# A change to a kernel

A Trainium2 kernel in Tile. Each change is traced through the code before it is run; then its result is given, and at the end why.

## The inputs

From the reference program:

~~~python
D_MODEL = 1024
BATCH = 1
SEQ = 512
DEPTH = 1
GRID_W = 64
HEAD_DIM = 64
A_HEADS = D_MODEL // (2 * HEAD_DIM)
A_KV_HEADS = A_HEADS // 4
A_WINDOW = 128
A_BLOCK = 128
B_HEADS = D_MODEL // (2 * HEAD_DIM)
B_KH_MAX = 8
B_KW = 16
D_FF = 4 * D_MODEL
EPS = 1e-6
A_WIDTH = A_HEADS * HEAD_DIM
A_KV_WIDTH = A_KV_HEADS * HEAD_DIM
B_WIDTH = B_HEADS * HEAD_DIM
IN_WIDTH = A_WIDTH + 2 * A_KV_WIDTH + 3 * B_WIDTH + 2 * D_MODEL
DEPTH_2 = 2
N_Q_HEADS = 8
N_KV_HEADS = 2
GQA_GROUP = N_Q_HEADS // N_KV_HEADS
ATTN_WIDTH = N_Q_HEADS * HEAD_DIM
KV_WIDTH = N_KV_HEADS * HEAD_DIM
N_CONV_GROUPS = 8
CONV_WIDTH = N_CONV_GROUPS * HEAD_DIM
MIX_WIDTH = ATTN_WIDTH + CONV_WIDTH
CONV_K = 3
WINDOW = 128
BLOCK = 128
D_FF_2 = 2816
NORM_EPS = 1e-6
Q_END = ATTN_WIDTH
K_END = Q_END + KV_WIDTH
V_END = K_END + KV_WIDTH
CB_END = V_END + CONV_WIDTH
CC_END = CB_END + CONV_WIDTH
CH_END = CC_END + CONV_WIDTH
IN_WIDTH_2 = CH_END
_drawn_inputs = setup_inputs
def setup_inputs(seed=0):
    out = dict(first_inputs(seed))
    for name, value in second_inputs(seed + 1).items():
        if name != "x":
            out[name + "_2"] = value
    return out
def setup_inputs(seed=0):
    import zlib
    import numpy as np
    out = dict(_drawn_inputs(seed))
    spreads = {}
    factors = {'norm_mix': 5.75,
     'b_gate': 21.407,
     'sink': 8.0,
     'rpb': 4.143,
     'attn_sink_2': 3.43,
     'norm_mlp': 6.297}
    for name, (base, spread) in spreads.items():
        noise = np.random.default_rng([zlib.crc32(name.encode()), seed]).standard_normal(out[name].shape)
        drawn = base * np.exp(spread * noise) if base else spread * noise
        out[name] = __import__('jax').numpy.asarray(drawn.astype(out[name].dtype))
    for name, factor in factors.items():
        out[name] = (out[name] * factor).astype(out[name].dtype)
    return out
~~~

## The kernel

This version passes the check below. Parts that the changes do not touch are left out, as marked.

~~~python
from contextlib import ExitStack
import numpy as np
import concourse.bass as bass
import concourse.tile as tile
from concourse import mybir
from concourse._compat import with_exitstack
F32 = mybir.dt.float32
F32R = mybir.dt.float32r
AF = mybir.ActivationFunctionType
ALU = mybir.AluOpType
PSUM = bass.MemoryType.PSUM
P = 128
S = 512
H = S // 2
D = 1024
KC = D // P
HD = 64
EPS = 1e-6
BIG = 1.0e30
QS = HD ** -0.5
UNIT = 1024
RAW_BUFS = 5
RING = 7
AHEAD = 5
TR_LAG = 2
VEC_NAMES = [("norm_mix", 0), ("norm_mlp", 0), ("norm_final", None),
             ("ffn1_norm_2", 0), ("ffn1_norm_2", 1), ("mix_norm_2", 0), ("mix_norm_2", 1),
             ("ffn2_norm_2", 0), ("ffn2_norm_2", 1), ("final_norm_2", None)]
VEC = {v: i for i, v in enumerate(VEC_NAMES)}
V_BG = 8 * len(VEC_NAMES)
V_CV = V_BG + 16
V_N = V_CV + 24
PRODUCTS = (1, 2, 6, 7, 5, 4, 3)
MIX1_HEAD = [("qa", 0), ("ka",), ("va",)]
FILL_AB = [("qa", 1), ("ga", 0), ("ga", 1), ("qa", 2), ("ga", 2), ("qa", 3), ("ga", 3), ("ga", 4),
# ... lines 36 to 38 left out
GB_ORDER = []
# ... lines 40 to 43 left out
FILL_C = [("q", 1), ("cc", 0), ("ch", 0), ("q", 2), ("cb", 0), ("cc", 1), ("q", 3), ("ch", 1), ("cb", 1)]
FILL_C += [(t, c) for c in (2, 3) for t in ("cc", "ch", "cb")]
def cut(sizes):
    ends = np.cumsum(sizes)
    return [list(range(e - n, e)) for e, n in zip(ends, sizes)]
SLICES1 = cut([4, 4, 6, 6, 6, 6])
SLICES2 = cut([4, 6, 6, 6])
def ffn_order(slices, pairs):
    steps = []
    first = pairs(slices[0])
    a, b = first[0], first[1]
    steps += [("P", a, 1), ("P", b, 1), ("P", a, 2), ("P", b, 2), ("norm", 0), ("P", a, 6), ("P", a, 7), ("norm", 1)]
    steps += [("P", a, p) for p in PRODUCTS[4:]] + [("P", b, p) for p in PRODUCTS[2:]]
    steps += [("P", p, k) for p in first[2:] for k in PRODUCTS]
    for s in range(1, len(slices)):
        ps = pairs(slices[s])
        atoms = [("D", s - 1, n, part) for n in range(KC) for part in range(2)]
        places, done = 3 * len(ps), 0
        for i, p in enumerate(ps):
            for j, group in enumerate(((1, 2), (6, 7), (5, 4))):
                steps += [("P", p, k) for k in group]
                upto = len(atoms) * (3 * i + j + 1) // places
                steps += atoms[done:upto]
                done = upto
            steps.append(("P", p, 3))
    s = len(slices) - 1
    for g in (range(0, 3), range(3, 6), range(6, 8)):
        steps += [("D", s, n, part) for part in range(2) for n in g]
    return steps
def pairs1(ms):
    return [ms[i] for i in range(0, len(ms), 2)]
def pairs2(ms):
    return list(ms)
def _two_heads(base, c):
    a = np.arange(HD)
    return np.concatenate([base + HD * c + a, base + HD * (c + 4) + a])
def _block(base, c):
    return base + P * c + np.arange(P)
def weight_plan():
# ... lines 83 to 85 left out
    items, blocks = [], {}
    def tile_(key, arr, layer, r, c, parts=(0, 1)):
        blocks[key] = (arr, layer, r, [c])
        items.extend((key, p) for p in parts)
    for key in MIX1_HEAD + FILL_AB + GB_ORDER:
# ... lines 91 to 98 left out
    for n in range(KC):
        tile_(("wo", n), "w_out", 0, rows, _block(0, n))
    def ffn(name, slices, pairs, ups, down, layer):
        for step in ffn_order(slices, pairs):
            if step[0] == "P":
                key = (name, "P", step[1])
                blocks[key] = (None, layer, rows, ups(step[1]))
                items.append((key, step[2]))
            elif step[0] == "D":
                key = (name, "D", step[1], step[2])
                blocks[key] = (down, layer, np.concatenate([_block(0, k) for k in slices[step[1]]]), [_block(0, step[2])])
                items.append((key, step[3]))
# ... lines 111 to 123 left out
    units, where = [], {}
    for key, _ in items:
        if key in where:
# ... lines 127 to 140 left out
    return items, blocks, units, where
def pair_unit(unit, blocks):
    return unit[0][0] in ("w_up", "ffn1_wg_2", "ffn1_wu_2", "ffn2_wg_2", "ffn2_wu_2")
def dist_a():
    d = np.abs(np.arange(P)[:, None] + P - np.arange(3 * P)[None, :]).astype(np.float32)
    return np.where(d <= 128, d, BIG).astype(np.float32)
def dist_c():
    d = np.arange(P)[:, None] + P - np.arange(2 * P)[None, :]
    return np.where((d >= 0) & (d < 128), d, BIG).astype(np.float32)
def mask_b():
    out = np.zeros((P, 2, 48), np.float32)
    for v, i in enumerate((0, 3)):
        c = np.arange(16) + 16 * i
        start = np.clip(c - 8, 0, 48)
        ca = np.arange(48) + 16 * (i - 1)
        ok = (ca[None] >= start[:, None]) & (ca[None] < start[:, None] + 16)
        out[:, v] = np.repeat(np.where(ok, 0.0, -BIG).astype(np.float32), 8, axis=0)
    return out.reshape(P, 2 * 48)
@with_exitstack
def two_blocks(ctx, tc, plan, xT, wstream, vecs, sinks, rpb_g, dists, masks, outT):
    nc = tc.nc
    items, blocks, units, where = plan
    cst = ctx.enter_context(tc.tile_pool(name="cst", bufs=1))
    raw_p = ctx.enter_context(tc.tile_pool(name="raw", bufs=RAW_BUFS))
    wt_p = ctx.enter_context(tc.tile_pool(name="wt", bufs=RING))
    ft_p = ctx.enter_context(tc.tile_pool(name="ft", bufs=5))
    at_p = ctx.enter_context(tc.tile_pool(name="at", bufs=3))
    sm_p = ctx.enter_context(tc.tile_pool(name="sm", bufs=3))
    acc_p = ctx.enter_context(tc.tile_pool(name="acc", bufs=3, space=PSUM))
    y_p = ctx.enter_context(tc.tile_pool(name="yp", bufs=1, space=PSUM))
    sp_p = ctx.enter_context(tc.tile_pool(name="sp", bufs=2, space=PSUM))
    ctx.enter_context(tc.manual_schedule())
    xt = cst.tile([P, KC, S], F32, name="xt")
    x = [xt[:, n, :] for n in range(KC)]
    slot = [cst.tile([P, S], F32R, name=f"r{n}") for n in range(50)]
    pth = cst.tile([P, 768], F32R, name="pth")
    ptl = cst.tile([P, 768], F32R, name="ptl")
    slot += [pth[:, :S], ptl[:, :S]]
    inv = cst.tile([P, S], F32, name="inv")
    inv2 = cst.tile([P, S], F32, name="inv2")
    vec = cst.tile([P, V_N], F32, name="vec")
    ident = cst.tile([P, P], F32, name="ident")
    ones = cst.tile([P, P], F32, name="ones")
    onec = cst.tile([P, 1], F32, name="onec")
    dummy = cst.tile([P, 1], F32, name="dummy")
    epst = cst.tile([P, 1], F32, name="epst")
    dst = cst.tile([P, 640], F32, name="dst")
    msk = cst.tile([P, 2, 48, 1], F32, name="msk")
    snk = cst.tile([P, 3, 8], F32, name="snk")
    nsnk = cst.tile([P, 3, 8], F32, name="nsnk")
    hbg = cst.tile([P, 16], F32, name="hbg")
    gfg = cst.tile([P, KC], F32, name="gfg")
    sqa = inv
    free = list(range(16, 52))
    def take(n, late=False):
        ids = [i for i in free if i >= 28] if late else list(free)
        got = ids[:n]
        assert len(got) == n, "no free slot"
        for i in got:
            free.remove(i)
        return got
    def give(ids):
        free.extend(ids)
        free.sort()
    def pair_of(ids):
        return slot[ids[0]], slot[ids[1]]
    xh = [slot[2 * n] for n in range(KC)]
    xl = [slot[2 * n + 1] for n in range(KC)]
    xop = list(zip(xh, xl))
    xs = []
    for i in range(4):
        s = slot[7 * i:7 * i + 7]
        lo, hi = slice(0, H), slice(H, S)
        xs.append({"b11": (s[0][:, lo], s[1][:, lo]), "t1": (s[0][:, hi], s[1][:, hi]),
                   "b21": (s[2][:, lo], s[3][:, lo]), "b22": (s[2][:, hi], s[3][:, hi]),
                   "t2": (s[4][:, lo], s[5][:, lo]), "t3": (s[4][:, hi], s[5][:, hi]),
                   "t4": (s[6][:, lo], s[6][:, hi]), "slots": s})
    st = {"unit": 0, "split": 0, "next": 0, "off": 0}
    raw, ready, live, sums_of, uses = {}, {}, set(), {}, {}
    for key, _ in items:
        for u, _ in where[key]:
            uses[u] = uses.get(u, 0) + 1
    def load_unit():
        u = st["unit"]
        if u >= len(units):
            return
        st["unit"] += 1
        w = sum(len(b[2]) for b in units[u])
        r = raw_p.tile([P, UNIT], F32, tag="raw", name=f"raw{u}")
        src = wstream[st["off"]: st["off"] + P * w].rearrange("(p f) -> p f", p=P)
        st["off"] += P * w
        nc.sync.dma_start(r[:, :w], src)
        raw[u] = r
    def parts_of(key, part):
        nk = len(blocks[key][2]) // P
        h = nk // 2
        return (0, h) if part == 0 else (h, nk)
    def split_item(idx):
        key, part = items[idx]
        h = wt_p.tile([P, S], F32R, tag="wh", name=f"wh{idx}")
        lo = wt_p.tile([P, S], F32R, tag="wl", name=f"wl{idx}")
        if blocks[key][0] is not None:
            (u, off), = where[key]
            k0, k1 = parts_of(key, part)
            src = raw[u][:, off + P * k0:off + P * k1]
        else:
            ra, rb = raw[where[key][0][0]], raw[where[key][1][0]]
            a11, a12, a21, a22 = ra[:, :S], ra[:, S:], rb[:, :S], rb[:, S:]
            new = sums_of.setdefault(key, {})
            def combine(name, p, q, op):
                new[name] = t = at_p.tile([P, 768], F32, tag="t", name=f"{name}_{idx}")[:, :S]
                nc.vector.tensor_tensor(t, p, q, op)
            if part == 6:
                combine("s1", a21, a22, ALU.add)
                combine("s2", new["s1"], a11, ALU.subtract)
            elif part == 7:
                combine("s3", a11, a21, ALU.subtract)
            elif part == 3:
                combine("s4", a12, new["s2"], ALU.subtract)
            src = {1: a11, 2: a12, 4: a22, 5: new.get("s1"), 6: new.get("s2"), 7: new.get("s3"), 3: new.get("s4")}[part]
        w = src.shape[1]
        nc.scalar.copy(h[:, :w], src)
        nc.vector.tensor_tensor(lo[:, :w], src, h[:, :w].bitcast(F32), ALU.subtract)
        ready[idx] = (h, lo)
        for u, _ in where[key]:
            uses[u] -= 1
            if uses[u] == 0:
                raw.pop(u)
                freed.append(u)
        while freed and min(freed) == st["oldest"]:
            freed.remove(st["oldest"])
            st["oldest"] += 1
            load_unit()
    freed = []
    st["oldest"] = 0
    def split_to(idx):
        oldest = min(live) if live else st["next"]
        idx = min(idx, oldest + RING - 1, len(items) - 1)
        while st["split"] <= idx:
            split_item(st["split"])
            st["split"] += 1
    def item(key, part, ahead=None):
        idx = st["next"]
        assert items[idx] == (key, part), (items[idx], (key, part))
        live.add(idx)
        split_to(idx + (AHEAD if ahead is None else ahead))
        st["next"] += 1
        return idx
    def done(idx):
        live.discard(idx)
        ready.pop(idx)
    class Tile:
        def __init__(self, key, opnd, pool=None):
            self.key, self.opnd, self.n, self.got = key, opnd, 0, {}
            pool, tag = pool or (acc_p, "acc")
            self.ps = pool.tile([P, S], F32, tag=tag, name="_".join(str(k) for k in key).replace("(", "").replace(")", ""))
        def fetch(self, part):
            self.got[part] = item(self.key, part)
        def mm(self, order):
            for kc in order:
                part = 0 if kc < parts_of(self.key, 0)[1] else 1
                for p in range(part + 1):
                    if p not in self.got:
                        self.fetch(p)
                h, lo = ready[self.got[part]]
                k0, k1 = parts_of(self.key, part)
                c = slice((kc - k0) * P, (kc - k0) * P + P)
                hx, lx = self.opnd[kc]
                self.n += 1
                end = self.n == len(self.opnd)
                nc.tensor.matmul(self.ps, h[:, c], hx, start=(self.n == 1), stop=False)
                nc.tensor.matmul(self.ps, h[:, c], lx, start=False, stop=False)
                nc.tensor.matmul(self.ps, lo[:, c], hx, start=False, stop=end)
            if self.n == len(self.opnd):
                for i in self.got.values():
                    done(i)
        def mm_part(self, part):
            k0, k1 = parts_of(self.key, part)
            self.mm(range(k0, k1))
    deferred, evacs = [], []
    def flush():
        todo, deferred[:] = deferred[:], []
        for f in todo:
            f()
    def evacuate():
        todo, evacs[:] = evacs[:], []
        for f in todo:
            f()
    def linear(key, opnd, evac):
        t = Tile(key, opnd)
        t.mm(range(len(opnd)))
        flush()
        evac(t.ps)
    def halves(key, opnd, evac):
        held = {}
        def one():
            held["t"] = Tile(key, opnd)
            held["t"].mm_part(0)
        def two():
            held["t"].mm_part(1)
            flush()
            evacuate()
            evacs.append(lambda: evac(held["t"].ps))
        return [one, two]
    def linear2(keys, opnd, evs, order, late, after=None):
        n_e = len(order) - late
        t0 = Tile(keys[0], opnd)
        t0.mm(order[:n_e])
        t1 = Tile(keys[1], opnd)
        t1.mm(order[:n_e])
        if n_e:
            t0.mm(order[n_e:])
            t1.mm(order[n_e:])
        else:
            for t in (t0, t1):
                t.fetch(0)
                t.fetch(1)
            for kc in order:
                t0.mm([kc])
                t1.mm([kc])
        if after:
            second = after()
            t2 = Tile(keys[2], opnd)
            t2.mm(order[:3])
            second()
            evs[0](t0.ps)
            evs[1](t1.ps)
            t2.mm(order[3:])
            evs[2](t2.ps)
        else:
            evs[0](t0.ps)
            evs[1](t1.ps)
    def ft(name):
        return ft_p.tile([P, S], F32, tag="ft", name=name)
    def big(tag, name):
        return at_p.tile([P, 768], F32, tag=tag, name=name)
    def split_act(src, hi, lo):
        nc.scalar.copy(hi, src)
        nc.vector.tensor_tensor(lo, src, hi.bitcast(F32), ALU.subtract)
    def bank(name, wide=False):
        t = sp_p.tile([P, 1024], F32, tag="sp", name=name)
        return t if wide else t[:, :512]
    def bank_y(name):
        return y_p.tile([P, 512], F32, tag="y", name=name)
    sums, xg = {}, {}
    def squares(n, acc, key, scale=None, adder=None, apart=False):
        sq = acc if n == 0 else ft(f"sq{key}{n}")
        if scale is None:
            nc.scalar.activation(sq, x[n], AF.Square)
        else:
            nc.scalar.activation(sq, x[n], AF.Square, scale=scale)
        def add():
            if n == KC - 1 and apart:
                sums[key] = (acc, sq)
                return
            sums[key] = (acc,)
            if n:
                (adder or nc.vector).tensor_tensor(acc, acc, sq, ALU.add)
        return add
    def prep(n, gcols, adder=None):
        g = gcols[:, n:n + 1]
        add = squares(n, sqa, "a", adder=adder)
        nc.scalar.activation(xh[n], x[n], AF.Copy, scale=g)
        nc.vector.scalar_tensor_tensor(xl[n], x[n], g, xh[n].bitcast(F32), ALU.mult, ALU.subtract)
        add()
    def prep_last(n, gcols):
        add = squares(n, sqa, "a", apart=True)
        nc.scalar.activation(x[n], x[n], AF.Copy, scale=gcols[:, n:n + 1])
        add()
    def prep_pairs(n, gcols, second=None):
        g = gcols[:, n:n + 1]
        d = xs[n % 4]
        s = d["slots"]
        lo, hi = slice(0, H), slice(H, S)
        if n < 4:
            t = big("bias" if n < 3 else "t", f"xg{n}")
            xg[n] = (t[:, 0:H], t[:, 2 * H:])
            nc.scalar.activation(t[:, H:2 * H], x[n][:, lo], AF.Copy, scale=g)
            nc.scalar.activation(t[:, 0:H], x[n][:, hi], AF.Copy, scale=g)
            nc.vector.tensor_tensor(t[:, 2 * H:], t[:, 0:H], t[:, H:2 * H], ALU.subtract)
            nc.scalar.copy(s[0], t[:, H:])
            nc.vector.tensor_tensor(s[1], t[:, H:], s[0].bitcast(F32), ALU.subtract)
            add = squares(n, sqa, "a", None if second is None else second[0][:, n:n + 1])
        else:
            b12, t1 = xg.pop(n - 4)
            b = ft(f"xg{n}")
            nc.scalar.activation(b, x[n], AF.Copy, scale=g)
            nc.scalar.copy(s[2], b)
            t = ft(f"t23_{n}")
            u = ft(f"t4_{n}")
            nc.vector.tensor_tensor(t[:, lo], b[:, hi], t1, ALU.subtract)
            nc.vector.tensor_tensor(t[:, hi], b[:, hi], b12, ALU.subtract)
            nc.vector.tensor_tensor(s[3], b, s[2].bitcast(F32), ALU.subtract)
            nc.scalar.copy(s[4], t)
            nc.vector.tensor_tensor(u[:, lo], b[:, lo], t[:, lo], ALU.subtract)
            add = squares(n, sqa, "a", None if second is None else second[0][:, n:n + 1])
            nc.vector.tensor_tensor(s[5], t, s[4].bitcast(F32), ALU.subtract)
            nc.scalar.copy(s[6][:, lo], u[:, lo])
            nc.vector.tensor_tensor(s[6][:, hi], u[:, lo], s[6][:, lo].bitcast(F32), ALU.subtract)
        add()
        if second is not None:
            squares(n, second[1], "f")()
    def var_of(vp, *keys):
        for m, key in enumerate(keys):
            two = sums.pop(key)
            for i in range(4):
                for j, acc in enumerate(two):
                    nc.tensor.matmul(vp[:, 4 * m + i:4 * m + i + 1], acc[:, P * i:P * i + P], onec,
                                     start=(j == 0), stop=(j == len(two) - 1))
        return vp
    def diagonal(v4):
        dg = ft("dg")
        nc.vector.tensor_tensor(dg.rearrange("p (i t) -> p i t", i=4), ident[:, None, :].to_broadcast([P, 4, P]),
                                v4[:, :, None].to_broadcast([P, 4, P]), ALU.mult)
        return dg
    def spread(dg, sp):
        nc.tensor.matmul(sp, ones, dg, start=True, stop=True)
        return sp
    def make_inv(new_bank=bank, copy=True):
        vp = var_of(new_bank("varp"), "a")
        v4 = sm_p.tile([P, 4], F32, tag="v4", name="v4")
        nc.scalar.activation(v4, vp[:, 0:4], AF.Sqrt, bias=epst)
        nc.vector.reciprocal(v4, v4)
        dg = diagonal(v4)
        def second():
            sp = spread(dg, new_bank("spread"))
            if copy:
                nc.scalar.copy(inv, sp)
            return sp
        return second
    def preload(func):
        nc.scalar.activation(dummy, epst, func)
    def vcols(key):
        o = 8 * VEC[key]
        return vec[:, o:o + 8]
    def make_attention(kind, q, k, v, y, bias_of, sink_idx, band):
        def keys(i):
            return [i + b for b in band if 0 <= i + b < 4]
        state = {}
        def qk(s):
            c, i = divmod(s, 4)
            ks = keys(i)
            n = P * len(ks)
            sp = bank(f"s{kind}{s}", True).rearrange("p (g k) -> p g k", g=2)
            qh, ql = q(c)
            kh, kl = k(c)
# ... lines 487 to 492 left out
            bt = bias_of(c, i)
            t = big("t", f"t{kind}{s}").rearrange("p (g k) -> p g k", g=2)
            mx = sm_p.tile([P, 8], F32, tag="mx", name=f"mx{kind}{s}")
            for g in range(2):
                nc.vector.tensor_tensor_reduce(
                    out=t[:, g, :n], in0=sp[:, g, :n], in1=bt[:, g, :n], scale=1.0, scalar=-3.0e38,
                    op0=ALU.add, op1=ALU.max, accum_out=mx[:, g:g + 1])
            nm = mx[:, 2:4]
            if sink_idx is None:
                nc.vector.tensor_scalar(nm, mx[:, 0:2], -1.0, None, ALU.mult)
            else:
                sv = snk[:, sink_idx, :].rearrange("p (g c) -> p c g", g=2)[:, c, :]
                nsv = nsnk[:, sink_idx, :].rearrange("p (g c) -> p c g", g=2)[:, c, :]
                nc.vector.scalar_tensor_tensor(nm, mx[:, 0:2], -1.0, nsv, ALU.mult, ALU.min)
                nc.vector.tensor_tensor(mx[:, 4:6], nm, sv, ALU.add)
            state[s] = (t, mx, n, ks)
        def soft(s):
            t, mx, n, ks = state[s]
            if sink_idx is not None:
                nc.scalar.activation(mx[:, 6:8], mx[:, 4:6], AF.Exp)
            den = sm_p.tile([P, 4], F32, tag="den", name=f"den{kind}{s}")
            for g in range(2):
                nc.scalar.activation(t[:, g, :n], t[:, g, :n], AF.Exp, bias=mx[:, 2 + g:3 + g],
                                     accum_out=den[:, g:g + 1])
            def rest():
                if sink_idx is not None:
                    nc.vector.tensor_tensor(den[:, 0:2], den[:, 0:2], mx[:, 6:8], ALU.add)
                nc.vector.reciprocal(den[:, 2:4], den[:, 0:2])
                for g in range(2):
                    nc.vector.tensor_scalar(t[:, g, :n], t[:, g, :n], den[:, 2 + g:3 + g], None, ALU.mult)
            return rest
        def tr(s):
            t, mx, n, ks = state[s]
            pp = bank(f"pt{kind}{s}", True)
            pv = pp.rearrange("p (j g q) -> p j g q", g=2, q=P)
            for j in range(len(ks)):
                for g in range(2):
                    nc.tensor.transpose(pv[:, j, g, :], t[:, g, P * j:P * j + P], ident)
            w = 256 * len(ks)
            split_act(pp[:, :w], pth[:, :w], ptl[:, :w])
            state[s] = ks
# ... lines 534 to 554 left out
    def run_attention(steps, fillers, needs, head=1):
        n = len(steps)
        slots = n + TR_LAG + 1
        hold = [50, 51]
        assert all(i in free for i in hold)
# ... lines 560 to 563 left out
        def fill():
            if not parts:
                key, c, make = queue.pop(0)
                fs = make()
                parts.extend((key if i == len(fs) - 1 else None, c / len(fs), f) for i, f in enumerate(fs))
            key, c, f = parts.pop(0)
            cost[0] += c
            f()
            have.add(key)
        def fill_to(share, slack):
            while (queue or parts) and cost[0] < total * share - slack:
                fill()
        for _ in range(2 * head):
# ... lines 577 to 601 left out
        give(hold)
    def scaled(ps, name, scale=1.0):
        t = ft(name)
        if scale == 1.0:
            nc.vector.tensor_tensor(t, ps, inv, ALU.mult)
        else:
            nc.vector.scalar_tensor_tensor(t, ps, scale, inv, ALU.mult, ALU.mult)
        return t
    def scaled_by_columns(ps, name, scale=1.0):
        t = ft(name)
        nc.vector.scalar_tensor_tensor(
            t.rearrange("p (c r) -> p r c", r=8), ps.rearrange("p (r c) -> p r c", r=8), scale,
            inv.rearrange("p (r c) -> p r c", r=8), ALU.mult, ALU.mult)
        return t
    def ev_split(ids, scale=1.0, turn=scaled):
        def f(ps):
            split_act(turn(ps, "evs", scale), slot[ids[0]], slot[ids[1]])
        return f
    def ev_v(ids, turn=scaled):
        def f(ps):
            t = turn(ps, "evv")
            def to_tokens():
                vp = bank("vtr")
                for j in range(4):
                    nc.tensor.transpose(vp[:, P * j:P * j + P], t[:, P * j:P * j + P], ident)
                split_act(vp, slot[ids[0]], slot[ids[1]])
            deferred.append(to_tokens)
        return f
    def y_plain(ids, frees, when_done=None):
        def f(c, ip, yp):
            if c not in ids:
                ids[c] = take(2, late=True)
            hi, lo = pair_of(ids[c])
            cs = slice(256 * ip, 256 * ip + 256)
            for g in range(2):
                r = slice(HD * g, HD * g + HD)
                src = yp[r, :, g, :]
                nc.scalar.copy(hi[r, cs].rearrange("p (a q) -> p a q", a=2), src)
                nc.vector.tensor_tensor(lo[r, cs].rearrange("p (a q) -> p a q", a=2), src,
                                        hi[r, cs].rearrange("p (a q) -> p a q", a=2).bitcast(F32), ALU.subtract)
            if ip == 1:
                give(frees(c))
                if c == 3 and when_done is not None:
                    when_done.append(True)
        return f
    def ev_res(n, scale, prepare):
        def f(ps):
            nc.vector.scalar_tensor_tensor(x[n], ps, scale, x[n], ALU.mult, ALU.add)
            if prepare:
                prepare(n)
        return f
# ... lines 653 to 660 left out
    for _ in range(RAW_BUFS - 2):
# ... lines 662 to 686 left out
    def ev_ga(n):
        def f(ps):
            nc.scalar.activation(mg[n], scaled(ps, "evg"), AF.Tanh, scale=0.5, bias=hbg[:, n:n + 1])
        return f
    def ev_pa(n):
        def f(ps):
            nc.vector.scalar_tensor_tensor(mg[n], mg[n], 1.0, ps, ALU.add, ALU.mult)
        return f
    gbt = {}
    def ev_gb(n):
        def f(ps):
            gbt[n] = t = scaled(ps, f"gb{n}")
            nc.scalar.activation(t, t, AF.Tanh, scale=0.5, bias=hbg[:, 8 + n:9 + n])
        return f
# ... lines 701 to 716 left out
    def alibi(kind, d0, w):
        def f(c, i):
            if (kind, c) not in bias_cache:
                bt = big("bias", f"al{kind}{c}").rearrange("p (g k) -> p g k", g=2)
                for g in range(2):
                    nc.vector.tensor_scalar(bt[:, g, :w], dst[:, d0:d0 + w], -(2.0 ** -(c + 4 * g + 1)), None, ALU.mult)
                bias_cache[(kind, c)] = bt
            bt = bias_cache[(kind, c)]
            return bt[:, :, P:] if i == 0 else bt
        return f
    def ids_pair(ids):
        return lambda c: pair_of(ids[c])
    def rpb_load(c, v):
        bt = big("bias", f"bb{c}{v}").rearrange("p (g k) -> p g k", g=2)
        nc.gpsimd.dma_start(bt, rpb_g[c, v % 2].rearrange("p (g n) -> p g n", g=2))
        bias_cache[(c, v)] = bt
    def rpb_bias(c, i):
        v = (0, 1, 1, 2)[i]
        if (c, v) not in bias_cache:
            rpb_load(c, v)
        bt = bias_cache[(c, v)]
        lo, hi = (P, 384) if i == 0 else (0, 256) if i == 3 else (0, 384)
        if v != 1:
            for g in range(2):
                w = bt[:, g, lo:hi].rearrange("p (c r) -> p c r", r=8)
                nc.vector.tensor_tensor(w, w, msk[:, v // 2, lo // 8:hi // 8, :].to_broadcast([P, (hi - lo) // 8, 8]), ALU.add)
        if i != 2:
            nv = (c, v + 1) if v < 2 else (c + 1, 0)
            if nv[0] < 4 and nv not in bias_cache:
                rpb_load(*nv)
        return bt[:, :, P:] if i == 0 else bt
    f_a = make_attention("a", ids_pair(qa), lambda c: pair_of(ka), lambda c: pair_of(va),
                         y_plain(ya, lambda c: qa[c] + (ka + va if c == 3 else []), ya_done),
                         alibi("a", 0, 384), 0, (-1, 0, 1))
    f_b = make_attention("b", ids_pair(qb), ids_pair(kb), ids_pair(vb),
                         y_plain(yb, lambda c: qb[c] + kb[c] + vb[c]), rpb_bias, None, (-1, 0, 1))
    def needs_ab(s):
        c = s % 16 // 4
        if s < 16:
            return [("qa", c)] if c else []
        return [("qb", c), ("kb", c), ("vb", c)]
    run_attention([(*f_a, s) for s in range(16)] + [(*f_b, s) for s in range(16)],
                  [fill(k) for k in FILL_AB], needs_ab)
    ybop = [pair_of(yb[k]) for k in range(4)]
    give([i for c in range(4) for i in ya[c]])
    mo = [take(2, late=True) for _ in range(KC)]
    def ev_pb(n):
        def f(ps):
            t = gbt.pop(n)
            nc.vector.scalar_tensor_tensor(
                t.rearrange("p (r c) -> p r c", r=8), t.rearrange("p (r c) -> p r c", r=8), 1.0,
                ps.rearrange("p (c r) -> p r c", r=8), ALU.add, ALU.mult)
            nc.vector.tensor_tensor(t, mg[n], t, ALU.add)
            nc.gpsimd.dma_start(x[n], xv[:, n, :])
            split_act(t, slot[mo[n][0]], slot[mo[n][1]])
        return f
    for key in GB_ORDER:
# ... lines 774 to 777 left out
    give([i for c in range(4) for i in yb[c]])
    def out_linear(prefix, op, order, scale, prepare):
        keys = [prefix + ("wo", n) for n in range(KC)]
        linear2(keys[:2], op, [ev_res(0, scale, prepare), ev_res(1, scale, prepare)], order, 1)
        for n in range(2, KC):
            linear(keys[n], op, ev_res(n, scale, prepare))
        preload(AF.Sqrt)
    out_linear((), [pair_of(i) for i in mo], ar, 0.5, lambda n: prep_pairs(n, vcols(("norm_mlp", 0))))
    for i in mo:
        give(i)
    A_OF = {1: "b11", 2: "b21", 6: "t2", 7: "t3", 5: "t1", 4: "t4", 3: "b22"}
    def feed_forward(name, slices, pairs, start, finish, scale, prepare):
        held, tiles, hid = {}, {}, {}
        norm = {}
        lo, hi = slice(0, H), slice(H, S)
        def product(m, p):
            key = (name, "P", m)
            if p == 1:
                held[m] = {"X": acc_p.tile([P, S], F32, tag="acc", name=f"X{m}"), "g": ft(f"g{m}"), "u": ft(f"u{m}")}
                yz = sp_p.tile([P, 1024], F32, tag="sp", name=f"YZ{m}")
                held[m]["Y"], held[m]["Z"] = yz[:, 0:H], yz[:, S:S + H]
            d = held[m]
            out = d["Y"] if p == 2 else d["Z"] if p in (7, 4) else d["X"][:, :H]
            idx = item(key, p)
            h, l = ready[idx]
            for k in range(4):
                hx, lx = xs[k][A_OF[p]]
                c = slice(P * k, P * k + P)
                first = k == 0 and p in (1, 2, 7)
                skip = p not in (1, 2, 7)
                nc.tensor.matmul(out, h[:, c], hx, start=first, stop=False, skip_group_check=skip)
                nc.tensor.matmul(out, h[:, c], lx, start=False, stop=False, skip_group_check=skip)
                nc.tensor.matmul(out, l[:, c], hx, start=False, stop=(k == 3), skip_group_check=skip)
            done(idx)
            g, u = d["g"], d["u"]
            if p == 1:
                nc.scalar.copy(g[:, lo], out)
            elif p == 2:
                nc.vector.tensor_tensor(g[:, lo], out, g[:, lo], ALU.add)
            elif p == 6:
                nc.scalar.copy(u[:, lo], out)
            elif p == 7:
                nc.scalar.copy(u[:, hi], out)
            elif p == 5:
                nc.scalar.copy(g[:, hi], out)
                nc.vector.tensor_tensor(u[:, hi], u[:, hi], g[:, hi], ALU.add)
            elif p == 4:
                nc.vector.tensor_tensor(u[:, lo], out, u[:, lo], ALU.add)
            else:
                finish(m, g, u, out, hid)
                held.pop(m)
        def down(s, n, part):
            last = s == len(slices) - 1
            if part == 0:
                tiles[n] = Tile((name, "D", s, n), [pair_of(hid[m]) for m in slices[s]], None if last else (y_p, "y"))
            tiles[n].mm_part(part)
            if part == 1:
                if last and n == 0:
                    preload(AF.Sqrt)
                ev_res(n, scale, prepare if last else None)(tiles.pop(n).ps)
                if n == KC - 1:
                    for m in slices[s]:
                        give(hid.pop(m))
        for step in ffn_order(slices, pairs):
            if step[0] == "P":
                product(*step[1:])
                flush()
            elif step[0] == "D":
                down(*step[1:])
            elif step[1] == 0:
                norm["second"] = start()
            else:
                norm["second"]()
    def finish_relu(m, g, u, c12, hid):
        lo, hi = slice(0, H), slice(H, S)
        nc.vector.scalar_tensor_tensor(g[:, hi], c12, 0.0, inv[:, hi], ALU.max, ALU.mult)
        nc.vector.scalar_tensor_tensor(g[:, lo], g[:, lo], 0.0, inv[:, lo], ALU.max, ALU.mult)
        nc.vector.scalar_tensor_tensor(u, u, 0.0, inv, ALU.max, ALU.mult)
        for k, t in ((m, g), (m + 1, u)):
            hid[k] = take(2, late=True)
            nc.scalar.activation(t, t, AF.Square)
            split_act(t, *pair_of(hid[k]))
    def finish_silu(m, g, u, c12, hid):
        lo, hi = slice(0, H), slice(H, S)
        nc.vector.tensor_tensor(g[:, hi], c12, inv[:, hi], ALU.mult)
        nc.vector.tensor_tensor(g[:, lo], g[:, lo], inv[:, lo], ALU.mult)
        nc.scalar.activation(g, g, AF.Silu)
        nc.vector.tensor_tensor(u, u, inv, ALU.mult)
        hid[m] = take(2, late=True)
        nc.vector.tensor_tensor(u, u, g, ALU.mult)
        split_act(u, *pair_of(hid[m]))
    gf = vcols(("norm_final", None))
    sqf = big("t", "sqf")[:, :S]
    feed_forward("mlp", SLICES1, pairs1, lambda: make_inv(bank_y), finish_relu, 1.0,
                 lambda n: prep_pairs(n, gfg, (gf, sqf)))
    def boundary_inv():
        vp = var_of(bank_y("varp"), "a", "f")
        v4 = sm_p.tile([P, 4], F32, tag="v4", name="v4")
        f4 = sm_p.tile([P, 4], F32, tag="f4", name="f4")
        nc.vector.tensor_scalar(v4, vp[:, 4:8], EPS, EPS, ALU.add, ALU.mult)
        nc.vector.tensor_tensor(v4, v4, vp[:, 0:4], ALU.add)
        nc.scalar.activation(v4, v4, AF.Sqrt)
        nc.vector.reciprocal(v4, v4)
        dg = diagonal(v4)
        nc.scalar.activation(f4, vp[:, 4:8], AF.Sqrt, bias=epst)
        def second():
            nc.scalar.copy(inv, spread(dg, bank_y("spread")))
            nc.vector.reciprocal(f4, f4)
            dg2 = diagonal(f4)
            def residual():
                invf = big("bias", "invf")[:, :S]
                nc.scalar.copy(invf, spread(dg2, bank_y("invf")))
                for n in range(KC):
                    nc.vector.scalar_tensor_tensor(x[n], x[n], gf[:, n:n + 1], invf, ALU.mult, ALU.mult)
            deferred.append(residual)
        return second
    def mix2(l):
        qs, ys, tmp = {0: take(2)}, {}, {}
        ks, vs = take(2), take(2)
        linear2([(l,) + k for k in MIX2_HEAD], xop, [ev_split(qs[0], QS), ev_split(ks), ev_v(vs)], ar, 1, make_inv)
        cs = [take(2, late=True) for _ in range(4)]
        nc.vector.tensor_tensor(inv2, inv, inv, ALU.mult)
        def tap(j, c):
            o = V_CV + 12 * l + 4 * j + c
            return vec[:, o:o + 1]
        def ev_conv(kind, c):
            def f(ps):
                if kind == "cc":
                    tmp["cc"] = u = ft("cc")
                    nc.vector.tensor_tensor(u, ps, inv2, ALU.mult)
                elif kind == "ch":
                    u = tmp["cc"]
                    nc.vector.tensor_tensor(u, u, ps, ALU.mult)
                    tmp["y"] = yv = ft("cy")
                    nc.scalar.activation(yv, u, AF.Copy, scale=tap(2, c))
                    nc.vector.scalar_tensor_tensor(yv[:, 1:], u[:, :S - 1], tap(1, c), yv[:, 1:], ALU.mult, ALU.add)
                    nc.vector.scalar_tensor_tensor(yv[:, 2:], u[:, :S - 2], tap(0, c), yv[:, 2:], ALU.mult, ALU.add)
                else:
                    b = scaled(ps, "cb")
                    nc.vector.tensor_tensor(b, b, tmp["y"], ALU.mult)
                    split_act(b, *pair_of(cs[c]))
            return f
        def fl(key):
            def make():
                if key[0] == "q":
                    qs[key[1]] = take(2)
                    return halves((l,) + key, xop, ev_split(qs[key[1]], QS))
                return halves((l,) + key, xop, ev_conv(*key))
            return (key, 1.0, make)
        f_c = make_attention(f"c{l}", ids_pair(qs), lambda c: pair_of(ks), lambda c: pair_of(vs),
                             y_plain(ys, lambda c: qs[c] + (ks + vs if c == 3 else [])),
                             alibi(f"c{l}", 384, 256), 1 + l, (-1, 0))
        run_attention([(*f_c, s) for s in range(16)], [fl(k) for k in FILL_C],
                      lambda s: [("q", s // 4)] if s >= 4 else [])
        both = [ys[c] for c in range(4)] + cs
        out_linear((l,), [pair_of(i) for i in both], [4, 5, 6, 7, 0, 1, 2, 3], 1.0,
                   lambda n: prep_pairs(n, vcols(("ffn2_norm_2", l))))
        for i in both:
            give(i)
    for l in range(2):
        feed_forward((l, "ffn1"), SLICES2, pairs2, (lambda: make_inv(bank_y)) if l else boundary_inv, finish_silu, 0.5,
                     lambda n: prep(n, vcols(("mix_norm_2", l))))
        mix2(l)
        feed_forward((l, "ffn2"), SLICES2, pairs2, lambda: make_inv(bank_y), finish_silu, 0.5,
                     (lambda n: prep_last(n, vcols(("final_norm_2", None)))) if l else
                     (lambda n: prep_pairs(n, vcols(("ffn1_norm_2", 1)))))
    last = make_inv(copy=False)()
    for n in range(KC):
        nc.vector.tensor_tensor(x[n], x[n], last, ALU.mult)
        (nc.sync if n % 2 else nc.scalar).dma_start(outT[P * n:P * n + P, :], x[n])
    assert st["next"] == len(items)
def kernel(**inputs):
# ... lines 950 to 989 left out
    args = [nc.dram_tensor(n, a.shape, mybir.dt.from_np(a.dtype), kind="ExternalInput").ap() for n, a in arrays.items()]
    out = nc.dram_tensor("out", (D, S), F32, kind="ExternalOutput").ap()
# ... lines 992 to 996 left out
~~~

## The check

Each version is built for the chip and then run in the instruction-level simulator with its race detector on. The run must end, and the outputs must be finite and agree with the reference within bounds. A version can fail by a data race, a semaphore race, a deadlock, NaN or inf, wrong values, a read of memory that it has not written, or a refusal by the build. The simulator fills memory that was never written with NaN and refuses most reads of bytes that still belong to an earlier tile. Tile gives a tile its slot at its first write; tiles of one tag take their slots in the order in which the code first writes them, while other ready work may be reordered; a deadlock over slots is found when the kernel is built.

## Change 1, to the kernel above

~~~diff
--- before.py
+++ after.py
@@ -216,7 +216,7 @@
                    "t2": (s[4][:, lo], s[5][:, lo]), "t3": (s[4][:, hi], s[5][:, hi]),
                    "t4": (s[6][:, lo], s[6][:, hi]), "slots": s})
     st = {"unit": 0, "split": 0, "next": 0, "off": 0}
-    raw, ready, live, sums_of, uses = {}, {}, set(), {}, {}
+    raw, ready, live, sums_of, uses, combined = {}, {}, set(), {}, {}, set()
     for key, _ in items:
         for u, _ in where[key]:
             uses[u] = uses.get(u, 0) + 1
@@ -235,8 +235,23 @@
         nk = len(blocks[key][2]) // P
         h = nk // 2
         return (0, h) if part == 0 else (h, nk)
+    def combine(idx):
+        if idx >= len(items) or idx in combined:
+            return
+        combined.add(idx)
+        key, part = items[idx]
+        if blocks[key][0] is None and part in (6, 7, 3):
+            ra, rb = raw[where[key][0][0]], raw[where[key][1][0]]
+            a11, a12, a21, a22 = ra[:, :S], ra[:, S:], rb[:, :S], rb[:, S:]
+            new = sums_of.setdefault(key, {})
+            for name, p, q, op in {6: (("s1", a21, a22, ALU.add), ("s2", "s1", a11, ALU.subtract)),
+                                   7: (("s3", a11, a21, ALU.subtract),), 3: (("s4", a12, "s2", ALU.subtract),)}[part]:
+                new[name] = t = big("t", f"{name}_{idx}")[:, :S]
+                p, q = (new[v] if isinstance(v, str) else v for v in (p, q))
+                nc.vector.tensor_tensor(t, p, q, op)
     def split_item(idx):
         key, part = items[idx]
+        combine(idx)
         h = wt_p.tile([P, S], F32R, tag="wh", name=f"wh{idx}")
         lo = wt_p.tile([P, S], F32R, tag="wl", name=f"wl{idx}")
         if blocks[key][0] is not None:
@@ -245,21 +260,13 @@
             src = raw[u][:, off + P * k0:off + P * k1]
         else:
             ra, rb = raw[where[key][0][0]], raw[where[key][1][0]]
-            a11, a12, a21, a22 = ra[:, :S], ra[:, S:], rb[:, :S], rb[:, S:]
-            new = sums_of.setdefault(key, {})
-            def combine(name, p, q, op):
-                new[name] = t = at_p.tile([P, 768], F32, tag="t", name=f"{name}_{idx}")[:, :S]
-                nc.vector.tensor_tensor(t, p, q, op)
-            if part == 6:
-                combine("s1", a21, a22, ALU.add)
-                combine("s2", new["s1"], a11, ALU.subtract)
-            elif part == 7:
-                combine("s3", a11, a21, ALU.subtract)
-            elif part == 3:
-                combine("s4", a12, new["s2"], ALU.subtract)
-            src = {1: a11, 2: a12, 4: a22, 5: new.get("s1"), 6: new.get("s2"), 7: new.get("s3"), 3: new.get("s4")}[part]
+            new = sums_of.get(key, {})
+            src = {1: ra[:, :S], 2: ra[:, S:], 4: rb[:, S:]}.get(part)
+            if src is None:
+                src = new[{5: "s1", 6: "s2", 7: "s3", 3: "s4"}[part]]
         w = src.shape[1]
         nc.scalar.copy(h[:, :w], src)
+        combine(idx + 1)
         nc.vector.tensor_tensor(lo[:, :w], src, h[:, :w].bitcast(F32), ALU.subtract)
         ready[idx] = (h, lo)
         for u, _ in where[key]:
@@ -289,6 +296,13 @@
     def done(idx):
         live.discard(idx)
         ready.pop(idx)
+    class hid_of:
+        def __init__(self, hid, ms):
+            self.hid, self.ms = hid, ms
+        def __len__(self):
+            return len(self.ms)
+        def __getitem__(self, k):
+            return pair_of(self.hid[self.ms[k]])
     class Tile:
         def __init__(self, key, opnd, pool=None):
             self.key, self.opnd, self.n, self.got = key, opnd, 0, {}
@@ -788,7 +802,7 @@
     A_OF = {1: "b11", 2: "b21", 6: "t2", 7: "t3", 5: "t1", 4: "t4", 3: "b22"}
     def feed_forward(name, slices, pairs, start, finish, scale, prepare):
         held, tiles, hid = {}, {}, {}
-        norm = {}
+        norm, later = {}, []
         lo, hi = slice(0, H), slice(H, S)
         def product(m, p):
             key = (name, "P", m)
@@ -798,7 +812,7 @@
                 held[m]["Y"], held[m]["Z"] = yz[:, 0:H], yz[:, S:S + H]
             d = held[m]
             out = d["Y"] if p == 2 else d["Z"] if p in (7, 4) else d["X"][:, :H]
-            idx = item(key, p)
+            idx = item(key, p, 0)
             h, l = ready[idx]
             for k in range(4):
                 hx, lx = xs[k][A_OF[p]]
@@ -824,12 +838,14 @@
             elif p == 4:
                 nc.vector.tensor_tensor(u[:, lo], out, u[:, lo], ALU.add)
             else:
-                finish(m, g, u, out, hid)
+                later.extend(finish(m, g, u, out, hid))
                 held.pop(m)
         def down(s, n, part):
             last = s == len(slices) - 1
+            while part == 1 and not set(slices[s]) <= set(hid):
+                later.pop(0)()
             if part == 0:
-                tiles[n] = Tile((name, "D", s, n), [pair_of(hid[m]) for m in slices[s]], None if last else (y_p, "y"))
+                tiles[n] = Tile((name, "D", s, n), hid_of(hid, slices[s]), None if last else (y_p, "y"))
             tiles[n].mm_part(part)
             if part == 1:
                 if last and n == 0:
@@ -840,10 +856,17 @@
                         give(hid.pop(m))
         for step in ffn_order(slices, pairs):
             if step[0] == "P":
+                todo = later[:1]
+                del later[:1]
                 product(*step[1:])
+                for f in todo:
+                    f()
+                split_to(st["next"] - 1 + AHEAD)
                 flush()
             elif step[0] == "D":
                 down(*step[1:])
+                if later:
+                    later.pop(0)()
             elif step[1] == 0:
                 norm["second"] = start()
             else:
@@ -853,19 +876,21 @@
         nc.vector.scalar_tensor_tensor(g[:, hi], c12, 0.0, inv[:, hi], ALU.max, ALU.mult)
         nc.vector.scalar_tensor_tensor(g[:, lo], g[:, lo], 0.0, inv[:, lo], ALU.max, ALU.mult)
         nc.vector.scalar_tensor_tensor(u, u, 0.0, inv, ALU.max, ALU.mult)
-        for k, t in ((m, g), (m + 1, u)):
+        nc.scalar.activation(g, g, AF.Square)
+        nc.scalar.activation(u, u, AF.Square)
+        def split(k, t):
             hid[k] = take(2, late=True)
-            nc.scalar.activation(t, t, AF.Square)
             split_act(t, *pair_of(hid[k]))
+        return [lambda: split(m, g), lambda: split(m + 1, u)]
     def finish_silu(m, g, u, c12, hid):
         lo, hi = slice(0, H), slice(H, S)
         nc.vector.tensor_tensor(g[:, hi], c12, inv[:, hi], ALU.mult)
         nc.vector.tensor_tensor(g[:, lo], g[:, lo], inv[:, lo], ALU.mult)
-        nc.scalar.activation(g, g, AF.Silu)
         nc.vector.tensor_tensor(u, u, inv, ALU.mult)
-        hid[m] = take(2, late=True)
-        nc.vector.tensor_tensor(u, u, g, ALU.mult)
-        split_act(u, *pair_of(hid[m]))
+        def split():
+            hid[m] = take(2, late=True)
+            split_act(u, *pair_of(hid[m]))
+        return [lambda: nc.scalar.activation(g, g, AF.Silu), lambda: nc.vector.tensor_tensor(u, u, g, ALU.mult), split]
     gf = vcols(("norm_final", None))
     sqf = big("t", "sqf")[:, :S]
     feed_forward("mlp", SLICES1, pairs1, lambda: make_inv(bank_y), finish_relu, 1.0,
~~~

### Trace

1. Hunks in diff order.
   - The line after `st`: adds the set `combined`.
   - New `combine(idx)`: writes s1, s2, s3, s4 into `at_p` tag "t" (3 slots) on VectorE.
   - `split_item`: calls `combine(idx)` first, takes its source from `sums_of`, and calls `combine(idx + 1)` between the ScalarE copy and the VectorE subtract.
   - `hid_of`: lazy operand list.
   - `feed_forward`: a `later` list; `item(key, p, 0)`; `split_to(st["next"] - 1 + AHEAD)` after the product; `down` drains `later`.
   - `finish_relu`, `finish_silu`: return thunks holding the `take` and splits (slots r28 and up, "ft" tiles).

2. Names. `combine` calls `big`, defined further down in `two_blocks`. Only items with `blocks[key][0] is None` reach it, and these are first split during `out_linear`, after `big` exists. `raw` for parts 6, 7 and 3 was already loaded, because part 1 reads both `ra` and `rb`, and `uses` keeps both units until the last part. s1 serves part 5, and s2 serves parts 6 and 3. All are written under those names before they are read. This closes.

3. Thunks. For silu, P(m,3) queues Silu, multiply, split. With a following pair whose P1 and P2 are still to come, those run the first two. D(s-1,0,0) then uses only the first half of the slice (indices 0..2 of 6), whose `hid` entries exist, and the third thunk runs after it. Before any part 1, `while part == 1 and not set(slices[s]) <= set(hid)` drains the rest. At the last slice, D n = 0, 1, 2 with part 0 pops one thunk each. For relu, two thunks need two steps. `hid_of.__getitem__` therefore never meets a missing key.

4. Tag "ft", 5 slots. At the start g_a, g_b, dg, u_a and, at the boundary, dg2 make five. u_b comes at P(b,6), after dg's reader in `second`. In steady state the old g and u plus the new g make three when the split thunks run. No shortage arises here.

5. Ring. After `done(idx)` in a product, `split_to(next + 4)` stays below `oldest + RING - 1`. The wh and wl slots are held no longer than the ring bound permits.

6. Tag "t" in steady state. The order is s1, s2, s3, s4 with 3 slots. s4 is written in or after the split of part 4, so after the split of part 5, s1's last reader. The next pair's s1 comes after s2's last reader (s4), its s2 after s3's (in split 7), and its s3 after s4's (in split 3). All these readers come earlier on both engines. This closes inside a slice.

7. Does another "t" tile overlap the early combine? `prep_pairs` has `t = big("bias" if n < 3 else "t", f"xg{n}")`, so xg3 is a "t" tile. It is written at n = 3, and its last readers are in `prep_pairs(7)`: `tensor_tensor(t[:, lo], b[:, hi], t1, ...)` and the one with `b12`, both on VectorE. xg3 thus lives from wo 3 to the evacuation of wo 7.

8. The items split in that span, by hand. `item` asserts that the list order is the order of use, so after wo 7 part 0 (i) and part 1 (i+1) come a1 (i+2), b1 (i+3), a2 (i+4), b2 (i+5), a6 (i+6), a7 (i+7). In `linear` for wo 7, fetch(0) asks `split_to(i+5)`. At kc = 4, fetch(1) asks for i+1+5 = i+6; the bound is oldest + 6 = i+6. So a6 is split before `evac(t.ps)` runs `ev_res(7)` and `prep_pairs(7)`.

9. Old count at that point: xg3, s1, s2 make exactly 3 slots. s3 came only with a7's own split, at P(a,1), after `prep_pairs(7)`.

10. New count. At the latest `combine(a6)` writes s1 and s2 (in fact already from b2's split, through `combine(idx + 1)`). Then a6's split calls `combine(i+7)`, a7 part 7, which writes s3. Live tiles are xg3, s1 (still read by split 5), s2 (still read by s4) and s3: four tiles on three slots.

11. Can s3 get a slot? s1's release needs split 5 and s2's needs s4, both later than s3. The only other holder is xg3, whose readers come after s3's `nc.vector.tensor_tensor(t, p, q, op)` on the same VectorE stream. Before them on that stream also stands `ev_res(7)`, which makes x[7]. The kernel enters `tc.manual_schedule()`, so VectorE is taken to follow the order of the code; the Trainium skill states that its queue is strict FIFO. s3 then waits for xg3, and xg3's readers stand behind s3. That is a cycle.

12. Could reordering break it? `prep_pairs(7)` has no data dependence on s3, so a scheduler free to move VectorE work could run it first. `manual_schedule` speaks against that, though its body is not printed. `split_to`'s bound of `RING - 1` also reads as protection against exactly such a wait.

13. Other places. Leaving mlp, at D(7,1) the oldest live item is 7 part 0, so the split reaches b2, and `combine(idx + 1)` makes s1 and s2 while sqf and xg3 are both live: four again, with the same cycle through `prep_pairs(7)`. `mix2`'s `out_linear` repeats step 10. From ffn2 of layer 0 into ffn1 of layer 1, xg3, s1 and s2 fit.

14. The left-out parts of `weight_plan` and `run_attention` do not change step 8, since the assert in `item` fixes the order.

15. Weighing: the arithmetic of the sums, the thunks and the ring holds. The first fault met is the fourth "t" tile at wo 7 of the first block, where s3 waits on a release that sits behind it on VectorE. The builder should find this as a deadlock over slots. The remaining doubt is whether VectorE work may be moved ahead of s3.

Verdict before the run: it deadlocks (chance of passing: 17 in 100).

### Result

The version deadlocked.

~~~text
DeadlockException: Deadlock detected!
Tile raw58_3720 (needed by I-3721, InstDMACopy from kernel.py::232) is waiting for a slot of tag 'raw' of pool 'raw' (bufs=5); all of that tag's slots are held by raw53_3331, raw54_3341, raw55_3386, raw56_3431, raw57_3483.
Tile s3_121_3604 (needed by I-3605, InstTensorTensor from kernel.py::251) is waiting for a slot of tag 't' of pool 'at' (bufs=3); all of that tag's slots are held by s1_120_3584, s2_120_3586, xg3_3417.
If the tiles on a line above must be live at the same time, raise bufs= for their tag or give some of them another tag.
  line 1017, in kernel: with tile.TileContext(nc) as tc:
~~~

## Trying a fix

Steps 10 and 11: the second line names s3_121 waiting on s1_120, s2_120 and xg3; raw58 on the first is the waiting load. `combine(idx + 1)` must hold back while `xg` has an entry, which also cures the mlp exit of step 13.

~~~diff
--- before.py
+++ after.py
@@ -267,5 +267,6 @@
         w = src.shape[1]
         nc.scalar.copy(h[:, :w], src)
-        combine(idx + 1)
+        if not xg:
+            combine(idx + 1)
         nc.vector.tensor_tensor(lo[:, :w], src, h[:, :w].bitcast(F32), ALU.subtract)
         ready[idx] = (h, lo)
~~~

`prep_pairs(7)` pops the last entry of `xg`, so s3 is written behind xg3's readers; at wo 7 only xg3, s1 and s2 remain. At the mlp exit s1 and s2 come after `prep_pairs(7)`. There s3 waits for sqf, but its reader `var_of` runs on TensorE with weights split earlier, so that wait ends. Elsewhere the early sums stay. The delayed thunks have not been run to the end and remain the main risk. Chance of passing: 86 in 100.

The patched version passed the check.

The check passes, so the delayed thunks, the forecast's main risk, hold there. The patch cures the fault, though it was not run on a chip and no run isolated the mlp exit. "Elsewhere the early sums stay" is too wide: from ffn2 of layer 0 into ffn1 of layer 1, where `xg3`, `s1` and `s2` fit, the guard also delays the sums. That overlap is given up.

## Why change 1 failed

The deciding rule is that a tile may wait for a slot only if some holder's last access, read or write, can run before the new write. The message supplies the slot count and the holders, the code supplies the order, and the Trainium skill gives VectorE a strict FIFO queue. Before the change, part 7's own split wrote its sum, at `P(a,1)`, behind the readers in `prep_pairs(7)`.

On a chip. The build stops while the instructions are being ordered, so no program exists and nothing reaches a chip.

On a chip. The build stops while the instructions are being ordered, so no program exists and nothing reaches a chip.

The trace in hindsight. The trace's verdict was right, and steps 8 to 11 decided it. Three details beside the fault are false. Step 3 lets the third silu thunk run after `D(s-1,0,0)`, but with six pairs `places` is 18 and `16 * 1 // 18` is 0, so the first `D` stands after the next pair's part 7, and the split thunk has already run at its part 6. Step 4's count of three holds, but for silu the three "ft" tiles at that split are the old `u` and the new `g` and `u`: the multiply at part 2 was the old `g`'s last reader, and part 6 has written the new `u`. Step 5 says that `split_to(next + 4)` stays below the ring bound, but with part 0 of a `D` tile live the request can pass the bound, and the `min` in `split_to` clips it. None changes the conclusion of its step.

Step 12's doubt is settled: the build did not move `prep_pairs(7)` ahead of `s3`. Its reading of the `RING - 1` bound as a protection was a guess, and `manual_schedule` has no printed body.

Step 13's second fault, `s1` and `s2` beside `sqf` and `xg3` on leaving mlp, recounts to four tiles but was not run on its own. In the patched version `xg` still has entries when part 2 of b is split there, so both sums wait until `prep_pairs(7)` has been issued. The trace did not foresee the `raw58` line. The patch moves only where sums are written and leaves `RAW_BUFS` alone, and that wait ends too, so it followed from the wait of `s3`.

To carry over. When a change writes temporaries of a shared tag earlier, recount the live tiles of that tag wherever the write now falls, phase boundaries and tiles from other functions included. If no slot is free, check that at least one holder's release does not stand behind the new write, either on the same in-order engine or through a dependence on another engine.
